# A change to a kernel

A Trainium2 kernel in raw Bass. Each change is traced through the code before it is run; then its result is given, and at the end why.

## The inputs

From the reference program:

~~~python
D_MODEL = 1024
BATCH = 1
SEQ = 256
DEPTH = 2
HEAD_DIM = 64
GROUP_W = D_MODEL // 4
MIX_W = 4 * GROUP_W
DIFF_HEADS = GROUP_W // HEAD_DIM
DIFF_QK_DIM = HEAD_DIM // 2
CONV_W = GROUP_W
CONV_KERNEL = 31
GMLP_HEADS = GROUP_W // HEAD_DIM
GMLP_W = GROUP_W
CHUNK = 128
FOX_HEADS = GROUP_W // HEAD_DIM
FOX_W = GROUP_W
D_FF = ((8 * D_MODEL // 3 + 127) // 128) * 128
Q_BLOCK = 128
N_MOD = 9
EPS = 1e-6
NEG_INF = -1e30
DIFF_Q0 = 0
DIFF_K0 = DIFF_Q0 + DIFF_HEADS * 2 * DIFF_QK_DIM
DIFF_V0 = DIFF_K0 + DIFF_HEADS * 2 * DIFF_QK_DIM
CONV0 = DIFF_V0 + DIFF_HEADS * HEAD_DIM
GMLP0 = CONV0 + 2 * CONV_W
FOX_Q0 = GMLP0 + 2 * GMLP_W
FOX_K0 = FOX_Q0 + FOX_W
FOX_V0 = FOX_K0 + FOX_W
FOX_F0 = FOX_V0 + FOX_W
IN_COLS = FOX_F0 + FOX_HEADS
DIL_GROUPS = ((128, 1), (512, 4), (2048, 16))
HEADS_PER_DIL_GROUP = 4
N_HEADS_A = HEADS_PER_DIL_GROUP * len(DIL_GROUPS)
N_HEADS_B = 6
N_HEADS_C = 6
N_HEADS = N_HEADS_A + N_HEADS_B + N_HEADS_C
MIX_WIDTH = N_HEADS * HEAD_DIM
def setup_inputs(seed=0):
    out = dict(first_inputs(seed))
    for name, value in second_inputs(seed + 1).items():
        if name != "x":
            out[name + "_2"] = value
    return out
def setup_inputs(seed=0):
    import zlib
    import numpy as np
    out = dict(_drawn_inputs(seed))
    spreads = {}
    factors = {'diff_qk_g': 7.763,
     'diff_out_g': 5.028,
     'conv_b': 7.022,
     'conv_norm_g': 5.49,
     'conv_norm_b': 8.0,
     'gmlp_norm_g': 8.0,
     'gmlp_norm_b': 8.0,
     'gmlp_bs': 3.074,
     'fox_qk_g': 8.0}
    for name, (base, spread) in spreads.items():
        noise = np.random.default_rng([zlib.crc32(name.encode()), seed]).standard_normal(out[name].shape)
        drawn = base * np.exp(spread * noise) if base else spread * noise
        out[name] = jnp.asarray(drawn.astype(out[name].dtype))
    for name, factor in factors.items():
        out[name] = (out[name] * factor).astype(out[name].dtype)
    return out
~~~

## The kernel

This version passes the check below. Parts that the changes do not touch are left out, as marked.

~~~python
from contextlib import ExitStack
import math
import numpy as np
import concourse.bass as bass
from concourse import mybir
F32 = mybir.dt.float32
F32R = mybir.dt.float32r
ALU = mybir.AluOpType
ACT = mybir.ActivationFunctionType
AX = mybir.AxisListType
P = 128
D = 1024
S = 256
L = 2
KT = D // P
# ... lines 16 to 20 left out
MOD_TILES = 9 * KT
# ... lines 22 to 24 left out
RING = 4
# ... lines 26 to 28 left out
R_ADA_B, R_NORM_G, R_CONV_B, R_CONV_G, R_CONV_NB = 0, 72, 96, 98, 100
# ... lines 30 to 33 left out
O_BS = O_WST + 512
O_GG = O_BS + 256
# ... lines 36 to 40 left out
    at, parts = {}, []
    def put(name, a):
        at[name] = sum(p.shape[1] for p in parts)
# ... lines 44 to 55 left out
    cos, sin = np.ones((P, S)), np.zeros((P, S))
    for base in (0, 64):
        for half in (0, 8):
# ... lines 59 to 71 left out
    before = (k < q).astype(np.float32)
    before = np.concatenate([before[:P, :], before[P:, P:]], axis=1)
# ... lines 74 to 93 left out
        self.part, self.layer, self.count = "pre", None, {}
    def layers(self, block):
        for layer in range(L):
# ... lines 97 to 99 left out
        self.layer = None
# ... lines 101 to 103 left out
        self.part, self.count = part, {}
# ... lines 105 to 107 left out
    def step(self, mark=None, sem=None, by=1):
        s = sem or self.own
        self.count[s.name] = self.count.get(s.name, 0) + by
        if mark:
            self.plan.marks[self.part, mark] = (s.name, self.part, self.count[s.name])
        return by
# ... lines 114 to 119 left out
    def at(self, mark=None):
        if mark is None:
            return self._value(self.own.name, self.part, self.count.get(self.own.name, 0))
        if not self.old.marks:
            return 1
        for part in PARTS[PARTS.index(self.part)::-1]:
            if (part, mark) in self.old.marks:
                return self._value(*self.old.marks[part, mark])
        raise KeyError(mark)
    def _chunks(self, phase, n, one, two):
        layer = self.layer or 0
# ... lines 131 to 133 left out
    def freed(self, phase, i, before=False):
        return self._chunks(phase, (START[phase] + i) // RING + (1 if before else 2),
                            CHUNKS["one"] // RING, CHUNKS["two"] // RING)
    def arrived(self, phase, i):
        n = START[phase] + i
        y = 2 if phase in TWO else 0
        loads = n // RING + 1 + (y if phase in TWO and n >= START["y"] else 0)
        return 16 * self._chunks(phase, loads, CHUNKS["one"] // RING, CHUNKS["two"] // RING + y)
# ... lines 142 to 151 left out
FF_PARTS = ((0, 6), (6, 6), (12, 5), (17, 5))
DN_PARTS = ((0, 8), (8, 8), (16, 8), (24, 8))
assert sum(n for _, n in FF_PARTS) == FT
# ... lines 155 to 177 left out
Z_UNITS = (("ca", (0, 1), 768, False), ("cg", (2, 3), 1024, False), ("dq", (4,), 0, False), ("dk", (5,), 256, False),
# ... lines 179 to 182 left out
ROTARY = Z2_ORDER[:10]
BEFORE_HEADS = 13
Z2_UNITS = tuple((i, (2 * p, 2 * p + 1) if p < 2 else (p + 2,), 256 * i, 12 <= i < 18) for p, i in enumerate(Z2_ORDER))
# ... lines 186 to 188 left out
Z2_BETWEEN = between_heads()
AFTER_F2, AFTER_DN = ("f1", "z2 0"), ("z2 1", "final")
def slot_of(phase, i):
    return (START[phase] + i) % RING
# ... lines 193 to 209 left out
        self.name, self.kind, self.maps, self.out_tile, self.half = name, kind, maps, out_tile, half
# ... lines 211 to 213 left out
HEADS_TWO = [Head(f"a{j}", "soft", [(4 * g + j, (4 * g + j) // 2, (4 * g + j) // 2, f"window{g}") for g in range(3)],
                  j // 2, j % 2) for j in range(4)]
# ... lines 216 to 224 left out
def place_heads(heads):
    n = {"two banks": 0, "four banks": 0, "stick banks": 0, "tp": 0, "pb": 0, "ps": 0}
    banks = {"two banks": (2, 3), "four banks": (2, 3, 0, 1), "stick banks": (2, 3, 4, 5), "pb": (4, 5)}
    last = {}
    def take(kind, size, frees):
# ... lines 230 to 233 left out
        before = last.get((kind, i))
        last[kind, i] = frees
# ... lines 236 to 256 left out
def build(nc, dram, out, at, old):
    plan = Plan()
    with ExitStack() as ctx:
# ... lines 260 to 263 left out
        bank = ctx.enter_context(nc.psum_tensor("bank", [P, 8, 512], F32))
# ... lines 265 to 268 left out
        hn, hn_lo = sb("hn", KT, S, dtype=F32R), sb("hn_lo", KT, S, dtype=F32R)
        square, square_sum = sb("square", 2, S), sb("square_sum", S)
        rstd = sb("rstd", S)
# ... lines 272 to 276 left out
        norm2 = sb("norm2", 40)
        stat = sb("stat", 4, 16)
        small = sb("small", 64)
# ... lines 280 to 286 left out
        def view(start, *dims):
            n = int(np.prod(dims))
            assert start + n <= ARENA
            v = arena[:, start:start + n]
            names = " ".join(f"d{i}" for i in range(len(dims)))
            if len(dims) == 1:
                return v
            return v.rearrange(f"p ({names}) -> p {names}", **{f"d{i}": d for i, d in enumerate(dims[1:], 1)})
# ... lines 295 to 326 left out
        q2 = view(0, 24, S)
        k2 = view(6144, 12, S)
        v2 = view(9216, 2, MIXW2)
        gates = view(12288, 24, S)
        o2_hi, o2_lo = rounded("o2_hi", 18432, KT, S), rounded("o2_lo", 0, KT, S)
        merged_parts = rounded("merged_parts", 2048, 2, KT, S)
# ... lines 333 to 338 stand in the diff
        ident, ones = tab("ident"), tab("ones")
# ... lines 340 to 345 stand in the diff
        silu_done, relu_done = sem("silu_done"), sem("relu_done")
        parts_done = sem("parts_done")
        weights_rounded, weights_split = sem("weights_rounded"), sem("weights_split")
        weights_free = [sem(f"weights_free_{i}") for i in range(RING)]
        weights_in = [sem(f"weights_in_{i}") for i in range(RING)]
# ... lines 351 to 367 left out
        def _(sp):
# ... lines 369 to 387 left out
            for l in range(L):
                for r, name in ((R_ADA_B, "ada_b"), (R_CONV_B, "conv_b"), (R_CONV_G, "conv_norm_g"),
                                (R_CONV_NB, "conv_norm_b")):
                    src = dram[name][l].rearrange("(k p) -> k p", p=P)
# ... lines 392 to 517 left out
        def _(pe):
# ... lines 519 to 619 left out
            def merged_product(i):
                q, outs = split_slot("wo", i), [bank[:, 2 * (i % 2) + c, 0:S] for c in range(2)]
                for half in range(2):
# ... lines 623 to 635 left out
                    last.then_inc(weights_used, eng.step(f"used wo {i}" if half else f"half used wo {i}", weights_used))
            def norm_sum(n):
                pe.wait_ge(vector_done, eng.at(f"added {n} 5"))
                mm(norm_total, ones, square_sum[:], start=True, stop=False)
                for k in (6, 7):
# ... lines 641 to 646 stand in the diff
                for j in range(4):
                    js = slice(j * P, (j + 1) * P)
                    last = mm(bank[:, 7, col + j:col + j + 1], ada_acc[:, n % 2, js], ones[:, 0:1], start=True, stop=True)
# ... lines 650 to 669 left out
            def ada_turn(c):
                pe.wait_ge(scalar_done, eng.at(f"ada row {c}"))
                col = ada_column(c)
# ... lines 673 to 690 left out
            def ffn(s, layer, following):
                for p in range(PAIRS):
                    for r in range(2):
                        b = bank[:, 2 * (p % 2) + r].rearrange("p (c s) -> p c s", c=2)
                        free = ((silu_done, f"{s} hi {p - 2}") if r else (parts_done, f"{s} gated {p - 2}"),)
                        product(s + "in", (2 * p + r,), (b[:, 0], b[:, 1]), first=s if p == r == 0 else None,
                                free=free if p >= 2 else ())
# ... lines 698 to 709 left out
            def scores(hd, q, k, maps=(0, 1)):
                for m, (qi, ki, _, _) in enumerate(hd.maps):
                    if m not in maps:
                        continue
                    sbk, free = hd.sb[m]
# ... lines 715 to 727 left out
            def turned(hd, q, k, tile):
# ... lines 729 to 737 left out
                for m in range(len(hd.pb)):
                    pb, free = hd.pb[m]
# ... lines 740 to 744 left out
            def outputs(heads, i, v, tt):
# ... lines 746 to 750 left out
                for m in range(n):
                    for hd in pair:
                        pe.wait_ge(scalar_done, eng.at(f"copied {hd.name} {m}"))
                    for late in range(2):
                        for hd in pair:
                            rows = slice(64 * hd.half, 64 * hd.half + 64)
                            col = hd.maps[m][2] * P + 64 * hd.half
# ... lines 758 to 762 left out
            def attention(heads, q_of, tile, tt, filler, scored=0):
                for i in range(len(heads) + STEPS_AFTER):
                    if scored <= i < len(heads):
                        scores(heads[i], *q_of(heads[i])[:2])
                    filler(i, 0)
                    if i < len(heads) and len(heads[i].maps) == 3:
                        scores(heads[i], *q_of(heads[i])[:2], maps=(2,))
                    filler(i, 1)
                    due = [j for j, hd in enumerate(heads) if j + lag(heads, j) + 1 == i and hd.half]
                    for j in due:
                        if len(heads[j].ps) == 3:
                            outputs(heads, j, q_of(heads[j])[2], tt)
                    for j, hd in enumerate(heads):
                        if j + lag(heads, j) == i:
                            turned(hd, *q_of(hd)[:2], tile)
                    for j in due:
                        if len(heads[j].ps) < 3:
                            outputs(heads, j, q_of(heads[j])[2], tt)
            for layer in eng.layers("one"):
# ... lines 782 to 791 left out
                def z_unit(i):
                    name, chunks, _, tm = Z_UNITS[i]
                    b = bank[:, i % 4].rearrange("p (c s) -> p c s", c=2)
                    product("z", chunks, (b[:, 0], b[:, 1]), token_major=tm,
                            first="z" if i == 0 else None,
                            free=(z_free[name],) if name in z_free else ())
# ... lines 798 to 831 left out
                def between(i, rest):
# ... lines 833 to 847 left out
                    if i == 10:
                        pe.wait_ge(scalar_done, eng.at("od rstd"))
                        mixed_product(0, MIX_EARLY, {4: "mix parts 4", 2: "mix parts 2"})
                attention(HEADS_ONE, lambda hd: (qd, kd, vd) if hd.kind == "diff" else (qf, kf, vf),
                          tile1, turned1, between, scored=1)
                mixed_product(0, (0, 1, 6, 7), {0: "mix parts 0", 6: "heads d0 2", 7: "heads d0 3"})
                for i in range(1, 4):
                    mixed_product(i)
# ... lines 856 to 874 stand in the diff
                def filler(i, rest):
                    for p, half in Z2_BETWEEN[i][1:] if rest else Z2_BETWEEN[i][:1]:
                        z2_unit(p, (half,))
                    if not rest:
# ... lines 879 to 885 stand in the diff
                    q = split_slot("y", i)
                    half_ready("y", i, 0)
                    if i >= 2:
                        pe.wait_ge(vector_done, eng.at(f"merged parts {i - 2}"))
# ... lines 890 to 896 stand in the diff
                            ws = slice(c * P, (c + 1) * P)
                            for k in range(k0, k0 + nk):
                                if c == 0 and k == 4:
                                    half_ready("y", i, 1)
                                last = terms(b[:, c], w_hi[:, q, k, ws], w_lo[:, q, k, ws], o2_hi[:, k], o2_lo[:, k],
                                             False, k == k0, k == k0 + nk - 1)
                                if c == 1 and k == 3:
                                    last.then_inc(weights_used, eng.step(f"half used y {i}", weights_used))
                        if br == 1:
                            last.then_inc(tensor_done, eng.step(f"y {i}"))
                    last.then_inc(weights_used, eng.step(f"used y {i}", weights_used))
                for i in range(4):
                    merged_product(i)
                for i in range(16):
                    b = bank[:, i % 4].rearrange("p (c s) -> p c s", c=2)
                    product("up", (i,), (b[:, 0], b[:, 1]), first=None if i else "up",
                            free=((parts_done, f"up split {i - 4}"),) if i >= 4
# ... lines 914 to 945 left out
        def _(act):
# ... lines 947 to 964 left out
            def round_half(phase, i, half):
                r, q = slot_of(phase, i), split_slot(phase, i)
                k0, n = halves(phase, i)[half]
                act.wait_ge(weights_used, eng.split_chunk(phase, i) * 2 + half + 1)
                f(w_hi[:, q, half * 4:half * 4 + n], ring[:, r, k0:k0 + n], ACT.Copy).then_inc(weights_rounded, 1)
            def round_chunk(phase, i):
                act.wait_ge(weights_in[slot_of(phase, i)], eng.arrived(phase, i))
                for half in range(2):
                    round_half(phase, i, half)
            def round_to(phase, n):
                for i in range(ahead[0], n + 1):
                    round_chunk(phase, i)
                ahead[0] = max(ahead[0], n + 1)
# ... lines 978 to 980 left out
            def take_squares(n, ks):
                for k in ks:
                    act.wait_ge(vector_done, eng.at(f"h {n} {k}"))
                    if k >= 3:
                        act.wait_ge(vector_done, eng.at(f"added {n} {k - 2}"))
                    f(square[:, k % 2] if k else norm_rstd, h[:, k], ACT.Square) \
                        .then_inc(scalar_done, eng.step(f"square {n} {k}"))
            def norm_root(n, dst=norm_rstd, scale=-0.5):
                act.wait_ge(tensor_done, eng.at(f"sum {n}"))
# ... lines 990 to 1003 stand in the diff
                for k in range(KT):
                    act.wait_ge(vector_done, eng.at(f"normed k {n} {k}"))
                    if shift is None:
                        i = f(hn[:, k, :], normed[:, k % 2], ACT.Copy)
                    else:
                        i = f(hn[:, k, :], normed[:, k % 2], ACT.Identity, bias=mod[:, shift + k:shift + k + 1])
                    i.then_inc(scalar_done, eng.step(f"hi {n} {k}"))
                    for at_k, half in late:
                        if k == at_k:
                            if half == 0:
                                act.wait_ge(weights_in[slot_of(phase, 1)], eng.arrived(phase, 1))
                            round_half(phase, 1, half)
            def squares_and_norm(n, phase, shift=None):
                round_chunk(phase, 0)
                act.wait_ge(weights_in[slot_of(phase, 1)], eng.arrived(phase, 1))
                round_half(phase, 1, 0)
                take_squares(n, (6, 7))
                if phase[0] == "z":
                    round_half(phase, 1, 1)
                    norm(n, phase, shift)
                else:
                    norm(n, phase, shift, late=((4, 1),))
            def ffn(s, following):
                functions("silu_and_others")
                for p in range(PAIRS):
# ... lines 1029 to 1033 left out
                    for i in (2 * p + 2, 2 * p + 3):
                        if i < 2 * PAIRS:
                            round_chunk(s + "in", i)
                        else:
                            round_chunk(s + "out", i - 2 * PAIRS)
                    act.wait_ge(vector_done, eng.at(f"{s} mult {p}"))
                    f(gated[:, 2 * p:2 * p + 2, 0, :], bank[:, 2 * j].rearrange("p (c s) -> p c s", c=2), ACT.Copy) \
                        .then_inc(silu_done, eng.step(f"{s} hi {p}", silu_done))
                functions(ln_exp)
                for i in range(2, 16):
# ... lines 1044 to 1049 stand in the diff
                f(qs[:, j], bank[:, b], ACT.Square).then_inc(scalar_done, eng.step(f"{name} squares"))
            def group_rstd(name, b, j, width, after=None):
                act.wait_ge(tensor_done, eng.at(f"{name} sum"))
                if after:
                    act.wait_ge(vector_done, eng.at(after))
                f(rr[:, j], bank[:, b], ACT.Ln, bias=eps, scale=1.0 / width).then_inc(scalar_done, eng.step())
                act.wait_ge(scalar_done, eng.at())
                f(rr[:, j], rr[:, j], ACT.Exp, scale=-0.5).then_inc(scalar_done, eng.step(f"{name} rstd"))
            def exps(hd, tile):
# ... lines 1059 to 1071 left out
                scale = 32 ** -0.5 if hd.kind == "diff" else 1.0
# ... lines 1073 to 1094 left out
            def attention(heads, tile, tt, between, after):
                for i in range(len(heads) + STEPS_AFTER):
                    if i < len(heads):
                        exps(heads[i], tile)
                    between(i)
                    for j, hd in enumerate(heads):
                        if j + lag(heads, j) == i:
                            copies(hd, tile, tt)
                    after(i)
# ... lines 1104 to 1111 left out
            for layer in eng.layers("one"):
# ... lines 1113 to 1168 left out
                def between(i):
# ... lines 1170 to 1187 left out
                    if i == 8:
# ... lines 1189 to 1191 left out
                        for j in range(2):
                            f(mix[:, 2 + j, :], cd[:, j, :], ACT.Silu,
                              bias=par[:, R_CONV_NB + j:R_CONV_NB + j + 1],
                              scale=par[:, R_CONV_G + j:R_CONV_G + j + 1]) \
# ... lines 1196 to 1207 left out
                take_squares("f2", (2, 3))
                round_chunk("f2in", 0)
                take_squares("f2", (4, 5))
                act.wait_ge(weights_in[slot_of("f2in", 1)], eng.arrived("f2in", 1))
                round_half("f2in", 1, 0)
                take_squares("f2", (6, 7))
# ... lines 1214 to 1238 stand in the diff
                        copy_out(p)
                round_to("z2", BEFORE_HEADS + 3)
                def between(i):
                    for p, half in Z2_BETWEEN[i + 1] if i + 1 < len(Z2_BETWEEN) else ():
                        if half == 0:
                            round_to("z2", p + 2)
                def after(i):
# ... lines 1246 to 1250 left out
                    if i == len(Z2_BETWEEN) - 3:
                        round_chunk("y", 0)
                    if i == len(Z2_BETWEEN) - 2:
                        gate(0)
# ... lines 1255 to 1262 stand in the diff
                attention(HEADS_TWO, tile2, turned2, between, after)
                def merged_hi(i):
                    act.wait_ge(vector_done, eng.at(f"merged {i}"))
                    f(merged_parts[:, 0, 2 * i:2 * i + 2],
                      bank[:, 3 * (i % 2)].rearrange("p (c s) -> p c s", c=2), ACT.Copy) \
                        .then_inc(scalar_done, eng.step(f"merged hi {i}"))
# ... lines 1269 to 1272 left out
                act.wait_ge(weights_in[slot_of("y", 3)], eng.arrived("y", 3))
# ... lines 1274 to 1280 left out
                round_chunk("wo", 1)
                merged_hi(3)
                for i in range(4):
                    if i < 2:
                        round_chunk("wo", i + 2)
                    if i == 2:
# ... lines 1287 to 1293 stand in the diff
                norm_root("up", rstd[:], -1.0)
                for i in range(16):
                    act.wait_ge(weights_used, eng.at(f"used up {i}"))
                    if i >= 2:
                        act.wait_ge(vector_done, eng.at(f"up squared {i - 2}"))
                    f(act_tmp[:, i % 2], bank[:, i % 4], ACT.Relu).then_inc(relu_done, eng.step(f"up relu {i}", relu_done))
                    if i < 14:
                        round_chunk("up", i + 2)
                    else:
                        round_chunk("dn", i - 14)
                    act.wait_ge(vector_done, eng.at(f"up squared {i}"))
                    f(up2[:, 2 * i:2 * i + 2, 0, :], bank[:, i % 4].rearrange("p (c s) -> p c s", c=2), ACT.Copy) \
                        .then_inc(relu_done, eng.step(f"up hi {i}", relu_done))
                for i in range(2, 16):
# ... lines 1308 to 1313 stand in the diff
            f(roots, bank[:, 4, 0:2], ACT.Ln, bias=eps, scale=1.0 / D).then_inc(scalar_done, eng.step())
            act.wait_ge(scalar_done, eng.at())
            f(roots, roots, ACT.Exp, scale=-0.5).then_inc(scalar_done, eng.step())
# ... lines 1317 to 1326 left out
        def _(dve):
            eng = Engine(dve, vector_done, plan, old)
            tt, ts, stt = dve.tensor_tensor, dve.tensor_scalar, dve.scalar_tensor_tensor
            def col(t, i):
                return t[:, i:i + 1]
# ... lines 1332 to 1339 left out
            def ada_sum(layer, c):
# ... lines 1341 to 1344 left out
                part, turned_ = bank[:, 5 + c % 2], bank[:, 6 - c % 2]
# ... lines 1346 to 1368 left out
            def modulation(layer, first, last):
                if layer == first == 0:
                    dve.wait_ge(ada_reduced, 2)
                    dve.wait_ge(tensor_done, eng.at("first ada 3"))
                    sums = bank[:, 7, MOD_TILES:MOD_TILES + last]
                else:
                    place = 4 * ada_place(first // 4)
                    sums = ada_folded[:, place:place + last - first]
# ... lines 1377 to 1405 left out
            def scale_norm(n, gains, shift=None):
                dve.wait_ge(vector_done, eng.at())
                dve.wait_ge(scalar_done, eng.at(f"rstd {n}"))
                for k in range(KT + 1):
                    if k < KT:
                        if k >= 2:
                            dve.wait_ge(vector_done, eng.at())
                        stt(normed[:, k % 2], h[:, k, :], gains(k), norm_rstd,
                            ALU.mult, ALU.mult) \
                            .then_inc(vector_done, eng.step(f"normed k {n} {k}"))
                    if k:
                        dve.wait_ge(scalar_done, eng.at(f"hi {n} {k - 1}"))
                        if shift is None:
                            i = tt(hn_lo[:, k - 1, :], normed[:, (k - 1) % 2], hn[:, k - 1, :], ALU.subtract)
                        else:
                            i = stt(hn_lo[:, k - 1, :], normed[:, (k - 1) % 2], col(mod, shift + k - 1),
                                    hn[:, k - 1, :], ALU.add, ALU.subtract)
                        i.then_inc(vector_done, eng.step(f"split {n} {k - 1}"))
# ... lines 1424 to 1429 stand in the diff
                    if (s, p) == ("f2", 9):
                        ada_fold(layer, 2)
# ... lines 1432 to 1439 left out
                    dve.wait_ge(weights_used, eng.at(f"used {s}in {2 * p + 1}"))
# ... lines 1441 to 1451 left out
                for g in range(4):
# ... lines 1453 to 1455 left out
                    if g:
                        add_squares(following, g - 1)
                    for c in range(2):
                        k = 2 * g + c
                        if c == 0:
                            dve.wait_ge(tensor_done, eng.at(f"{s} out {g}"))
                        else:
# ... lines 1463 to 1468 stand in the diff
                    t, sp_ = tile[:, hd.tp[0][0]], tile[:, hd.tp[1][0]]
                    if hd.tp[1][1]:
                        dve.wait_ge(tensor_done, eng.at(hd.tp[1][1]))
                    dve.wait_ge(scalar_done, eng.at(f"ln {hd.name}"))
                    stt(sp_, bank[:, hd.sb[0][0], 0:SCW], 0.0, t, ALU.max, ALU.add) \
# ... lines 1474 to 1525 left out
            def pair_out(heads, i, dst):
# ... lines 1527 to 1530 left out
                b, mark = bank[:, 6 + hd.pair % 2, 0:S], f"heads {heads[0].name} {hd.pair}"
# ... lines 1532 to 1537 left out
            def conv_taps(n):
                for j in range(tap[0], min(tap[0] + n, CONV_K)):
                    if j:
                        dve.wait_ge(vector_done, eng.at())
                    for i in range(2):
                        w = col(par, O_CW + 2 * j + i)
                        src = yp[:, i, j:j + S]
                        part = bank[:, 7, i * S:(i + 1) * S]
# ... lines 1546 to 1551 left out
            def attention(heads, tile, dst, filler, scored=0):
                for i in range(len(heads) + STEPS_AFTER):
                    three = i < len(heads) and len(heads[i].maps) == 3
                    if scored <= i < len(heads):
                        maxima(heads[i], tile, (0, 1) if three else (0, 1, 2))
                    for j, hd in enumerate(heads):
                        if j + 1 == i:
                            scaling(hd, tile)
                    if three:
                        maxima(heads[i], tile, (2,))
                    for j in range(len(heads)):
                        if j + lag(heads, j) + 1 == i:
                            pair_out(heads, j, dst)
                    filler(i)
            for layer in eng.layers("one"):
# ... lines 1567 to 1656 left out
                gain, shift = par[:, O_GG:O_GG + 256], par[:, O_GG + 256:O_GG + 512]
# ... lines 1658 to 1668 left out
                bias = par[:, O_BS:O_BS + 256].rearrange("p (i o t) -> p i o t", i=2, o=1)
# ... lines 1670 to 1703 left out
                for i in range(4):
                    if i:
                        add_squares("f2", i - 1)
                    for c in range(2):
# ... lines 1708 to 1710 left out
                        else:
                            dve.wait_ge(weights_used, eng.at(f"used o {i}"))
# ... lines 1713 to 1715 left out
                scale_norm("f2", lambda k: col(der, 16 + k), 48)
                ffn("f2", 64, layer, AFTER_F2[layer])
            for layer in eng.layers("two"):
                if layer == 0:
# ... lines 1720 to 1728 stand in the diff
                    rot = bank[:, 5 + n % 2].rearrange("p (c s) -> p c s", c=2)
                    half = i % 6 == 4
# ... lines 1731 to 1733 left out
                    tt(by_cos[:, 0:t], src[:, 0:t], cosb[:, 0:t], ALU.mult) \
                        .then_inc(vector_done, eng.step(None if half else f"by cos {i}"))
                    dve.wait_ge(vector_done, eng.at())
                    tt(rot[:, 0:t], rot[:, 0:t], sinb[:, 0:t], ALU.mult).then_inc(vector_done, eng.step())
                    dve.wait_ge(vector_done, eng.at())
                    if i < 6:
# ... lines 1740 to 1746 stand in the diff
                            ts(dst[:, 0:t, m], rot[:, 0:t], tab("in64_eighth", 1, m), None, ALU.mult) \
                                .then_inc(vector_done, eng.step(f"rotated {i}" if m else None))
# ... lines 1749 to 1760 stand in the diff
                    merged = bank[:, 3 * (i % 2)].rearrange("p (c s) -> p c s", c=2)
                    t = act_tmp[:, 0].rearrange("p (c s) -> p c s", c=2)
                    for br in range(3):
                        if br == 2:
                            dve.wait_ge(weights_used, eng.at(f"used y {i}"))
                        b = bank[:, 3 * (i % 2) + br].rearrange("p (c s) -> p c s", c=2)
                        g = gates[:, 8 * br + 2 * i:8 * br + 2 * i + 2, :]
                        tt(t if br else merged, b, g, ALU.mult).then_inc(vector_done, eng.step())
# ... lines 1769 to 1773 left out
                    dve.wait_ge(scalar_done, eng.at(f"merged hi {i}"))
                    tt(merged_parts[:, 1, 2 * i:2 * i + 2], merged, merged_parts[:, 0, 2 * i:2 * i + 2], ALU.subtract) \
                        .then_inc(vector_done, eng.step(f"merged parts {i}"))
                for i in range(4):
                    if i:
                        add_squares("up", i - 1)
                    for c in range(2):
                        k = 2 * i + c
                        if c == 0:
                            dve.wait_ge(tensor_done, eng.at(f"wo {i}"))
                        else:
# ... lines 1785 to 1801 stand in the diff
                    dve.wait_ge(relu_done, eng.at(f"up hi {i}"))
                    two = slice(2 * i, 2 * i + 2)
                    tt(up2[:, two, 1, :], bank[:, i % 4].rearrange("p (c s) -> p c s", c=2), up2[:, two, 0, :],
                       ALU.subtract).then_inc(parts_done, eng.step(f"up split {i}", parts_done))
                for g in range(4):
                    if g:
                        add_squares(AFTER_DN[layer], g - 1)
                    for c in range(2):
                        k = 2 * g + c
                        if c == 0:
                            dve.wait_ge(tensor_done, eng.at(f"dn out {g}"))
                        else:
# ... lines 1814 to 1819 stand in the diff
                                .then_inc(vector_done, eng.step(f"weighted {k}"))
            eng._close()
    return plan
def kernel(**inputs):
    import concourse.bacc as bacc
    from concourse.bass_utils import run_bass_kernel_spmd
    table, at = constant_tables()
    arrays = {name: np.ascontiguousarray(inputs[name]) for name in IN_NAMES}
    arrays["constants"] = table
    def program(old):
        nc = bacc.Bacc("TRN2", target_bir_lowering=False, num_devices=1)
        dram = {n: nc.dram_tensor(f"in_{n}", a.shape, mybir.dt.from_np(a.dtype), kind="ExternalInput").ap()
# ... lines 1832 to 1834 left out
    _, counted = program(Plan())
    nc, _ = program(counted)
    r = run_bass_kernel_spmd(nc, [{f"in_{n}": a for n, a in arrays.items()}], core_ids=[0])
    return r.results[0]["out_0"]
~~~

## The check

Each version is built for the chip and then run in the instruction-level simulator with its race detector on. The run must end, and the outputs must be finite and agree with the reference within bounds. A version can fail by a data race, a semaphore race, a deadlock, NaN or inf, wrong values, a read of memory that it has not written, or a refusal by the build. The simulator fills memory that was never written with NaN and refuses most reads of bytes that still belong to an earlier tile.

## Change 1, to the kernel above

~~~diff
--- before.py
+++ after.py
@@ -333,6 +333,7 @@
         up2 = rounded("up2", 0, 32, 2, S)
         tile2, turned2 = view(20480, SLOTS, SCW), view(20480 + SLOTS * SCW, SLOTS, SCW)
         by_cos = view(20480, 2, S)
+        cos_by_rstd, sin_by_rstd = view(20992, S), view(21248, S)
         result, result_rows = view(16384, KT, S), view(0, 2, D)
         def tab(name, n=P, off=0):
             return const[:, at[name] + off:at[name] + off + n]
@@ -340,6 +341,8 @@
         norm_total, norm_rstd = bank[:, 4, 0:S], bank[:, 4, S:2 * S]
         normed = bank[:, 5:7, 0:S]
         eps = tab("eps", 1)
+        token_total, token_rstd = bank[:, 7, 0:2], small[:, 52:54]
+        by_token = rstd.rearrange("p (o s) -> p o s", o=1).to_broadcast([P, 2, S])
         tensor_done, scalar_done = sem("tensor_done"), sem("scalar_done")
         vector_done, pool_done = sem("vector_done"), sem("pool_done")
         weights_used = sem("weights_used")
@@ -641,6 +644,13 @@
                     pe.wait_ge(scalar_done, eng.at(f"square {n} {k}"))
                     last = mm(norm_total, ones, square[:, k % 2], start=False, stop=(k == 7))
                 last.then_inc(tensor_done, eng.step(f"sum {n}"))
+            def norm_tokens(n):
+                sums = (square_sum, square[:, 0], square[:, 1])
+                for i, squares in enumerate(sums):
+                    for t in range(2):
+                        last = mm(token_total[:, t:t + 1], squares[:, t * P:(t + 1) * P], ones[:, 0:1],
+                                  start=i == t == 0, stop=i == 2 and t == 1, skip_group_check=True)
+                last.then_inc(tensor_done, eng.step(f"tokens {n}"))
             def ada_reduce(layer, c):
                 n, col = ada_sums(layer, c), ada_column(c)
                 pe.wait_ge(ada_summed, n + 1)
@@ -856,19 +866,24 @@
                 norm_sum("f2")
                 ffn("f2", layer, AFTER_F2[layer])
             for layer in eng.layers("two"):
-                norm_sum(f"z2 {layer}")
+                def copied_by(i):
+                    return (scalar_done if 12 <= i < 18 else vector_done, f"z2 out {i}")
                 def freed_by(p):
                     i = Z2_UNITS[p][0]
-                    return (vector_done, f"by cos {i}") if i in ROTARY else (scalar_done, f"z2 out {i}")
+                    return (vector_done, f"by cos {i}") if i in ROTARY else copied_by(i)
                 def z2_unit(p, part=(0, 1)):
                     _, chunks, _, tm = Z2_UNITS[p]
                     b = (bank[:, p % 4] if p < BEFORE_HEADS else bank[:, p % 2]).rearrange("p (c s) -> p c s", c=2)
                     before = p - (4 if p <= BEFORE_HEADS else 2)
                     product("z2", chunks, (b[:, 0], b[:, 1]), token_major=tm, part=part,
-                            free=(freed_by(before),) if before >= 0 and 0 in part else (),
+                            free=(freed_by(before),) if before >= 0 and 0 in part
+                            else ((vector_done, f"h z2 {layer} {4 if layer else 6}"),) if p == 0 else (),
                             first=f"z2 {layer}" if p == 0 else None)
                 for p in range(BEFORE_HEADS):
                     z2_unit(p)
+                    if p == 0:
+                        norm_sum(f"z2 {layer}")
+                        norm_tokens(f"z2 {layer}")
                 pe.wait_ge(vector_done, eng.at(f"rotated {ROTARY[-1]}"))
                 pe.wait_ge(scalar_done, eng.at("z2 out 14"))
                 pe.wait_ge(vector_done, eng.at("unseen in parts"))
@@ -879,7 +894,8 @@
                         return
                     for unit, step in ((15, 5), (16, 9), (5, 11), (11, 11), (17, 13)):
                         if step == i:
-                            pe.wait_ge(scalar_done, eng.at(f"z2 out {unit}"))
+                            by, mark = copied_by(unit)
+                            pe.wait_ge(by, eng.at(mark))
                 attention(HEADS_TWO, lambda hd: (q2, k2, v2), tile2, turned2, filler)
                 y_parts = (("a", 0, 2), ("b", 2, 3), ("c", 5, 3))
                 for i in range(4):
@@ -890,7 +906,7 @@
                     for br, (_, k0, nk) in enumerate(y_parts):
                         if i == 0:
                             if br == 1:
-                                pe.wait_ge(scalar_done, eng.at("z2 out 29"))
+                                pe.wait_ge(vector_done, eng.at("z2 out 29"))
                             pe.wait_ge(vector_done, eng.at(f"heads a0 {(1, 4, 7)[br]}"))
                         b = bank[:, 3 * (i % 2) + br].rearrange("p (c s) -> p c s", c=2)
                         for c in range(2):
@@ -990,14 +1006,14 @@
                 f(rstd[:], norm_total, ACT.Ln, bias=eps, scale=1.0 / D).then_inc(scalar_done, eng.step())
                 act.wait_ge(scalar_done, eng.at())
                 f(dst, rstd[:], ACT.Exp, scale=scale).then_inc(scalar_done, eng.step(f"rstd {n}"))
-            def weigh_up(ks, gain_at):
+            def weigh(n, ks, gain_at):
                 for k in ks:
-                    act.wait_ge(vector_done, eng.at(f"h up {k}"))
+                    act.wait_ge(vector_done, eng.at(f"h {n} {k}"))
                     if k >= 2:
-                        act.wait_ge(vector_done, eng.at(f"split up {k - 2}"))
+                        act.wait_ge(vector_done, eng.at(f"split {n} {k - 2}"))
                     gain = norm2[:, gain_at + k:gain_at + k + 1]
                     f(normed[:, k % 2], h[:, k], ACT.Identity, scale=gain).then_inc(scalar_done, eng.step())
-                    f(hn[:, k, :], h[:, k], ACT.Identity, scale=gain).then_inc(scalar_done, eng.step(f"hi up {k}"))
+                    f(hn[:, k, :], h[:, k], ACT.Identity, scale=gain).then_inc(scalar_done, eng.step(f"hi {n} {k}"))
             def norm(n, phase, shift=None, begun=False, late=()):
                 if not begun:
                     norm_root(n)
@@ -1044,6 +1060,8 @@
                     round_chunk(s + "out", i)
                     if i in (5, 9, 13):
                         take_squares(following, (i // 2 - 2, i // 2 - 1))
+                        if following == "z2 0":
+                            weigh(following, (i // 2 - 2, i // 2 - 1), 0)
             def squares(name, b, j, i):
                 round_to("z", i + 1)
                 act.wait_ge(weights_used, eng.at(f"used z {i}"))
@@ -1214,25 +1232,30 @@
                 norm("f2", "f2in", 48, late=((4, 1),))
                 ffn("f2", AFTER_F2[layer])
             for layer in eng.layers("two"):
-                squares_and_norm(f"z2 {layer}", "z2")
+                round_chunk("z2", 0)
+                act.wait_ge(weights_in[slot_of("z2", 1)], eng.arrived("z2", 1))
+                round_half("z2", 1, 0)
+                weigh(f"z2 {layer}", (6, 7), 8 * layer)
+                take_squares(f"z2 {layer}", (6, 7))
+                round_half("z2", 1, 1)
                 ahead[0] = 2
+                round_to("z2", 3)
+                norm_root(f"z2 {layer}")
+                f(rstd[:], rstd[:], ACT.Exp, scale=-0.5).then_inc(scalar_done, eng.step(f"rstd by token {layer}"))
+                act.wait_ge(tensor_done, eng.at(f"tokens z2 {layer}"))
+                f(token_rstd, token_total, ACT.Ln, bias=eps, scale=1.0 / D).then_inc(scalar_done, eng.step())
+                act.wait_ge(scalar_done, eng.at())
+                f(token_rstd, token_rstd, ACT.Exp, scale=-0.5).then_inc(scalar_done, eng.step())
+                act.wait_ge(scalar_done, eng.at())
                 def copy_out(p):
                     i, chunks, _, _ = Z2_UNITS[p]
+                    if not 12 <= i < 18:
+                        return
                     act.wait_ge(weights_used, eng.at(f"used z2 {chunks[-1]}"))
                     b = bank[:, p % 4] if p < BEFORE_HEADS else bank[:, p % 2]
-                    b = b.rearrange("p (t s) -> p t s", t=2)
-                    if i == 5:
-                        for a in range(2):
-                            f(q2[:, 4 * i:4 * i + 4, :].rearrange("p (t a) s -> p t a s", a=2)[:, :, a], b, ACT.Identity,
-                              scale=tab("in64_eighth", 1, a)).then_inc(scalar_done, eng.step(f"z2 out {i}" if a else None))
-                        return
-                    if i == 11:
-                        dst = k2[:, 10:12, :]
-                    elif i < 18:
-                        dst = v2[:, :, 256 * (i - 12):256 * (i - 11)]
-                    else:
-                        dst = gates[:, 2 * (i - 18):2 * (i - 17), :]
-                    f(dst, b, ACT.Copy).then_inc(scalar_done, eng.step(f"z2 out {i}"))
+                    for t in range(2):
+                        f(v2[:, t, 256 * (i - 12):256 * (i - 11)], b[:, t * S:(t + 1) * S], ACT.Identity,
+                          scale=token_rstd[:, t:t + 1]).then_inc(scalar_done, eng.step(f"z2 out {i}" if t else None))
                 for p in range(BEFORE_HEADS):
                     round_to("z2", Z2_UNITS[p][1][-1] + 1)
                     if Z2_UNITS[p][0] not in ROTARY:
@@ -1255,8 +1278,7 @@
                     if i == len(Z2_BETWEEN) - 1:
                         round_chunk("y", 1)
                 def gate(i):
-                    if i == 2:
-                        act.wait_ge(scalar_done, eng.at("z2 out 29"))
+                    act.wait_ge(vector_done, eng.at(f"z2 out {26 + i}"))
                     for br in range(3):
                         g = gates[:, 8 * br + 2 * i:8 * br + 2 * i + 2, :]
                         f(g, g, ACT.Sigmoid).then_inc(scalar_done, eng.step(f"gate {i}" if br == 2 else None))
@@ -1287,7 +1309,7 @@
                         round_chunk("up", 0)
                     if i < 3:
                         take_squares("up", (2 * i, 2 * i + 1))
-                    weigh_up((2 * i, 2 * i + 1), 16 + 8 * layer)
+                    weigh("up", (2 * i, 2 * i + 1), 16 + 8 * layer)
                     if i == 3:
                         round_chunk("up", 1)
                 take_squares("up", (6, 7))
@@ -1308,6 +1330,8 @@
                     round_chunk("dn", i)
                     if i in (5, 9, 13):
                         take_squares(AFTER_DN[layer], (i // 2 - 2, i // 2 - 1))
+                        if AFTER_DN[layer] == "z2 1":
+                            weigh("z2 1", (i // 2 - 2, i // 2 - 1), 8)
             take_squares("final", (6, 7))
             roots = small[:, 48:50]
             act.wait_ge(tensor_done, eng.at("sum final"))
@@ -1424,6 +1448,11 @@
             def gated_scale(dst, scale_at, gain_at, layer):
                 return stt(der[:, dst:dst + 8], mod[:, scale_at:scale_at + 8], 1.0,
                            par_all[:, layer, gain_at:gain_at + 8], ALU.add, ALU.mult)
+            def weighed(n, g):
+                for k in (2 * g, 2 * g + 1):
+                    dve.wait_ge(scalar_done, eng.at(f"hi {n} {k}"))
+                    tt(hn_lo[:, k, :], normed[:, k % 2], hn[:, k, :], ALU.subtract) \
+                        .then_inc(vector_done, eng.step(f"split {n} {k}"))
             def ffn(s, gate_at, layer, following):
                 for p in range(PAIRS):
                     j = p % 2
@@ -1463,6 +1492,8 @@
                             dve.wait_ge(weights_used, eng.at(f"used {s}out {4 * g + 3}"))
                         stt(h[:, k], bank[:, out_bank(g, c), 0:S], col(der, 24 + k), h[:, k], ALU.mult, ALU.add) \
                             .then_inc(vector_done, eng.step(f"h {following} {k}"))
+                    if following == "z2 0" and g < 3:
+                        weighed(following, g)
             def maxima(hd, tile, maps=(0, 1, 2)):
                 st = stat[:, hd.u % 4]
                 if hd.kind == "stick":
@@ -1720,9 +1751,14 @@
                     for dst, src in ((ident_r, "ident"), (unseen, "before_neg")):
                         dve.tensor_copy(dst[:], tab(src)).then_inc(vector_done, eng.step("unseen in parts"))
                 dve.wait_ge(vector_done, eng.at())
-                scale_norm(f"z2 {layer}", lambda k: col(norm2, 8 * layer + k))
-                cosb = tab("cos", S).rearrange("p (o s) -> p o s", o=1).to_broadcast([P, 2, S])
-                sinb = tab("sin", S).rearrange("p (o s) -> p o s", o=1).to_broadcast([P, 2, S])
+                weighed(f"z2 {layer}", 3)
+                dve.wait_ge(scalar_done, eng.at(f"rstd z2 {layer}"))
+                for dst, src in ((cos_by_rstd, "cos"), (sin_by_rstd, "sin")):
+                    tt(dst, tab(src, S), norm_rstd, ALU.mult).then_inc(vector_done, eng.step())
+                dve.wait_ge(vector_done, eng.at())
+                dve.wait_ge(scalar_done, eng.at(f"rstd by token {layer}"))
+                cosb = cos_by_rstd.rearrange("p (o s) -> p o s", o=1).to_broadcast([P, 2, S])
+                sinb = sin_by_rstd.rearrange("p (o s) -> p o s", o=1).to_broadcast([P, 2, S])
                 for n, i in enumerate(ROTARY):
                     dve.wait_ge(weights_used, eng.at(f"used z2 {Z2_UNITS[n][1][-1]}"))
                     src = bank[:, n % 4].rearrange("p (c s) -> p c s", c=2)
@@ -1740,7 +1776,7 @@
                         dst = q2[:, 4 * i:4 * i + 4, :].rearrange("p (t a) s -> p t a s", a=2)
                         tt(rot[:, 0:t], rot[:, 0:t], by_cos[:, 0:t], ALU.add).then_inc(vector_done, eng.step())
                         for m in range(2 if half else 0):
-                            ts(dst[:, 1, m], src[:, 1], tab("in64_eighth", 1, m), None, ALU.mult) \
+                            stt(dst[:, 1, m], src[:, 1], tab("in64_eighth", 1, m), rstd[:], ALU.mult, ALU.mult) \
                                 .then_inc(vector_done, eng.step(f"by cos {i}" if m else None))
                         dve.wait_ge(vector_done, eng.at())
                         for m in range(2):
@@ -1749,12 +1785,26 @@
                     else:
                         k0 = 2 * (i - 6)
                         if half:
-                            dve.tensor_copy(k2[:, k0 + 1, :], src[:, 1]).then_inc(vector_done, eng.step(f"by cos {i}"))
+                            tt(k2[:, k0 + 1, :], src[:, 1], rstd[:], ALU.mult).then_inc(vector_done, eng.step(f"by cos {i}"))
                         tt(k2[:, k0:k0 + t, :], rot[:, 0:t], by_cos[:, 0:t], ALU.add) \
                             .then_inc(vector_done, eng.step(f"rotated {i}"))
                     dve.wait_ge(vector_done, eng.at())
-                attention(HEADS_TWO, tile2, lambda hd: (o2_hi[:, hd.out_tile, :], o2_lo[:, hd.out_tile, :]),
-                          lambda i: None)
+                def scaled_out(step):
+                    for p, half in Z2_BETWEEN[step]:
+                        i, chunks, _, _ = Z2_UNITS[p]
+                        if half == 0 or 12 <= i < 18:
+                            continue
+                        dve.wait_ge(weights_used, eng.at(f"used z2 {chunks[-1]}"))
+                        b = bank[:, p % 2].rearrange("p (t s) -> p t s", t=2)
+                        if i == 5:
+                            for a in range(2):
+                                stt(q2[:, 4 * i:4 * i + 4, :].rearrange("p (t a) s -> p t a s", a=2)[:, :, a], b,
+                                    tab("in64_eighth", 1, a), by_token, ALU.mult, ALU.mult) \
+                                    .then_inc(vector_done, eng.step(f"z2 out {i}" if a else None))
+                            continue
+                        dst = k2[:, 10:12, :] if i == 11 else gates[:, 2 * (i - 18):2 * (i - 17), :]
+                        tt(dst, b, by_token, ALU.mult).then_inc(vector_done, eng.step(f"z2 out {i}"))
+                attention(HEADS_TWO, tile2, lambda hd: (o2_hi[:, hd.out_tile, :], o2_lo[:, hd.out_tile, :]), scaled_out)
                 for i in range(4):
                     dve.wait_ge(tensor_done, eng.at(f"y {i}"))
                     dve.wait_ge(scalar_done, eng.at(f"gate {i}"))
@@ -1785,17 +1835,13 @@
                             dve.wait_ge(weights_used, eng.at(f"used wo {i}"))
                         tt(h[:, k, :], bank[:, 2 * (i % 2) + c, 0:S], h[:, k, :], ALU.add) \
                             .then_inc(vector_done, eng.step(f"h up {k}"))
-                    for k in (2 * i, 2 * i + 1):
-                        dve.wait_ge(scalar_done, eng.at(f"hi up {k}"))
-                        tt(hn_lo[:, k, :], normed[:, k % 2], hn[:, k, :], ALU.subtract) \
-                            .then_inc(vector_done, eng.step(f"split up {k}"))
-                rstd_2 = rstd.rearrange("p (o s) -> p o s", o=1).to_broadcast([P, 2, S])
+                    weighed("up", i)
                 for i in range(16):
                     dve.wait_ge(relu_done, eng.at(f"up relu {i}"))
                     if i == 0:
                         dve.wait_ge(scalar_done, eng.at("rstd up"))
                     both = bank[:, i % 4].rearrange("p (c s) -> p c s", c=2)
-                    tt(both, both, rstd_2, ALU.mult).then_inc(vector_done, eng.step())
+                    tt(both, both, by_token, ALU.mult).then_inc(vector_done, eng.step())
                     dve.wait_ge(vector_done, eng.at())
                     tt(bank[:, i % 4], act_tmp[:, i % 2], bank[:, i % 4], ALU.mult) \
                         .then_inc(vector_done, eng.step(f"up squared {i}"))
@@ -1814,6 +1860,8 @@
                             dve.wait_ge(weights_used, eng.at(f"used dn {4 * g + 3}"))
                         tt(h[:, k], bank[:, 2 * (g % 2) + c, 0:S], h[:, k], ALU.add) \
                             .then_inc(vector_done, eng.step(f"h {AFTER_DN[layer]} {k}"))
+                        if c and layer == 0 and g < 3:
+                            weighed("z2 1", g)
                         if layer + 1 == L:
                             dve.wait_ge(vector_done, eng.at())
                             ts(result[:, k], h[:, k], col(norm2, 32 + k), None, ALU.mult) \
~~~

### Trace

1. Hunks in order.
- Views `cos_by_rstd` and `sin_by_rstd` at arena 20992 and 21248. `token_total` is bank 7 columns 0:2, `token_rstd` is `small[:, 52:54]`, and `by_token` is a broadcast of `rstd`.
- PE: `norm_tokens`, six matmuls into bank 7. `z2_unit(0)` moves ahead of `norm_sum`, with a new `free`. Waits on `z2 out` move to `vector_done` outside units 12..17.
- ACT: `weigh_up` becomes `weigh(n, ...)`, also called in the f2 and dn output phases. The z2 head is rewritten, `copy_out` keeps only units 12..17, and `gate` waits on vector marks.
- DVE: `weighed` replaces `scale_norm` for z2. Rotary uses scaled tables, and `scaled_out` becomes the attention filler.

2. Arena. `by_cos` covers 20480..20992, cos 20992..21248, sin 21248..21504. `o2_hi` ends at 18432+2048 = 20480. `tile2` overlaps the new views. PE starts the heads only after `rotated {ROTARY[-1]}`, so nothing fills `tile2` from scores before the last read of cos and sin. Earlier users ended before `rstd z2`. Closed.

3. Does `weigh` overwrite `hn` while PE still reads it? At i=5 it waits `h z2 0 0`, which follows PE's output group 0. PE completes matmuls in program order, as the Trainium skill's TensorE page says, so the input products are done. In dn, "up" has likewise finished. Closed.

4. Can the early `weigh` and `weighed` deadlock?
- First trip: DVE g=0 writes h 0 and 1, then waits `hi 0` and `hi 1`. ACT at i=5 takes squares 0 and 1 and weighs 0 and 1, needing no split.
- Middle: at g=1 DVE adds squares 0,1 and writes h 2,3. ACT at i=9 needs `added 1`, then `split 0` and `split 1`, both issued by DVE before g=1.
- Later: i=13 needs `added 2`, `added 3`, `split 2` and `split 3`, all issued before DVE waits `hi 4`.
- Last: h 6 and 7 fall to `weigh(..., (6, 7), ...)` and `weighed(..., 3)`; split 4 and 5 came in g=2.

No cycle. `normed` sits in banks 5 and 6, and each reuse waits on the split two back.

5. Is `norm2` loaded when ACT first reads it in part one? Its load is left out. The printed head of part "two" contains no wait for it, though the passing code used it there, so the load wait lies earlier. ACT's first new read follows `h z2 0 0`, late in part one. No fault is visible.

6. `z2_unit(0)` in bank 0. For layer 1, dn group 2, c=0 uses bank 2*(2%2)+0 = 0 with k=4, matching `h z2 1 4`; group 3 uses banks 2 and 3. For layer 0 the mark is k=6. `out_bank` is left out, but eleven pairs end in banks 0 and 1, so an alternation starting at 2 and 3 puts group 3 in 0 and 1. Unit 1 follows `norm_sum`, whose square 7 waits h 7, so banks 0..3 are free.

7. Does moving `norm_sum` stall anything? Unit 0 needs hi and split to 7. ACT issues weigh 6,7, squares 6,7 and the rest of chunk 1 before `round_to("z2", 3)`, which needs unit 0 used. DVE's `weighed(3)` needs only hi 6 and 7. `norm_root` then waits `sum`. No circle.

8. `norm_tokens`. `i == t == 0` holds only on the first matmul, which clears bank 7's bits. The (0,1) matmul finds its column clear and overwrites; the other four add. This is the shared-bank idiom the Trainium skill's PSUM page allows. `square_sum` holds 0..5 and the two squares hold 6 and 7, giving the full sum. ACT reads after `tokens z2`. Attention reuses bank 7 only after heads wait on rotated, itself after `rstd by token`; the token Ln and Exp precede ACT's v copies, and PE waits `z2 out 14`. Ordered.

9. `rstd`: Ln, a wait, Exp into `norm_rstd`, then Exp in place. Only a write after a read lies between the Exps, and no wait orders it. DVE reads `rstd` after `rstd by token`. The next writer is `norm_root("up")`, after all h up. `small[:, 52:54]` lies within 64 columns; its other users are partly left out, with 48:50 visible.

10. Operands and values. `tt(dst, tab, norm_rstd)` has one PSUM input. The new `stt` and `tt` of the rotary units and of `scaled_out` each take one PSUM input with SBUF `rstd`. Rotary units get rstd through cos and sin, half units through `rstd[:]`, units 12..17 through `token_rstd[:, t]`, and 5, 11 and 18..29 through `by_token`. All thirty units are scaled once. Token-major halves t match the old `[P,2,256]` layout.

11. Does `scaled_out` make a circle? DVE step i runs `pair_out`, which waits for PE outputs of step i, then `scaled_out(i)`. PE's fillers of step i come before those outputs and wait for unit p-2 (p-4 for p = 13). Units 13..29 make 34 halves. `Z2_BETWEEN` is left out, but `round_chunk("y", 0)` at step len-3 after rounding one step ahead bounds it. With about one unit per step, p-2 is scaled two steps earlier. The replaced ACT copies had the same place after `copies(i)`. No circle shown.

12. `gate(i)` needs units 18+i, 22+i and 26+i; its wait names 26+i on DVE, last of the three if gates go in ascending order. `gate(0)` at len-2 needs DVE to finish unit 26, whose weights are already rounded. No cycle.

13. Who frees bank 0 for y branch 0? Unit 28 (p=28, bank 0) is now read by DVE, while branch 0 waits only `half_ready` and `heads a0 1`; the wait on 29 comes at branch 1. Formerly ACT's rounding of y 0 followed its copy of 28, an order now lost. A remaining path would be DVE work on head 15 at step 16, if there is any; later PE work on that head presumably follows it. If unit 28 falls at step 15 or earlier, as an even spread of 34 halves over steps 0..16 gives, that path would cover it. At step 16 or later it would be unordered. The placement and the head waits are left out.

14. Forecast: no printed line proves a failure. The riskiest access is y branch 0 writing bank 0 after `scaled_out` reads unit 28, probably covered by the path through head 15. If that order is missing, the failure would be a data race. A pass is the likelier result.

Verdict before the run: it passes the check (chance of passing: 73 in 100).

### Result

The version failed with a data race.

~~~text
PsumBankConflict: PSUM bank conflict (core 0): PE WRITE(bank) and the earlier DVE READ(bank) both use PSUM bank 0, partitions 0-31, and nothing orders them: the earlier instruction is DVE instruction #1342 and engine PE is only synchronized with DVE instructions through #1339.
Prior Instruction I-24678 : DVE TensorTensor wait:S[weights_used]>=434 out=[dt.float32@arena_set+17408:[[25088, 128], [1, 512]]] in=[dt.float32@bank_set:[[4096, 128], [1, 512]], dt.float32@rstd_set:[[256, 128], [0, 2], [1, 256]]] op=AluOpType.mult  update:S[vector_done]++1
Current Instruction I-13081 :  PE Matmult wait:S[vector_done]>=1120 out=[dt.float32@bank_set:[[4096, 128], [1, 256]]] in=[dt.float32r@o2_hi_55_set:[[2048, 128], [1, 256]], dt.float32r@w_hi_set:[[4096, 128], [1, 128]]] start_tensor_calc=True stop_tensor_calc=False tile_size=(128, 128) tile_position=(0, 0) 
~~~

## Trying a fix

Step 13 found this fault: DVE #1342 writes arena 17408, which is gates row 20 and hence unit 28, while PE is synchronized only through #1339. Branch 0 needs its own wait on `z2 out 28`; branch 1 keeps 29.

~~~diff
--- before.py
+++ after.py
@@ -906,6 +906,6 @@
                     for br, (_, k0, nk) in enumerate(y_parts):
                         if i == 0:
-                            if br == 1:
-                                pe.wait_ge(vector_done, eng.at("z2 out 29"))
+                            if br < 2:
+                                pe.wait_ge(vector_done, eng.at(f"z2 out {28 + br}"))
                             pe.wait_ge(vector_done, eng.at(f"heads a0 {(1, 4, 7)[br]}"))
                         b = bank[:, 3 * (i % 2) + br].rearrange("p (c s) -> p c s", c=2)
~~~

Branch 0 then writes bank 0 only after DVE has read unit 28, and branch 1 keeps its order behind unit 29 in bank 1. PE issues both units before the y products, and DVE waits for y only after all of `scaled_out`, so no circle arises. The remaining risk is a fault later in the run, in the wo, up or dn phases or layer 1, which the first stop hid. A pass is likely. Chance of passing: 84 in 100.

The patched version passed the check.

The run confirms that one wait on `z2 out 28` removes the reported race, and the check found no second fault behind it; the patched version was not run on a chip. Where units 28 and 29 stand in the fillers rests on `Z2_ORDER` and `Z2_BETWEEN`, which are left out; that no circle arises is borne out by the run, which ended. The patch cures the fault and keeps the whole change. It gives up only the start of branch 0 before that read, which was unsafe. Moving the wait on `z2 out 29` ahead of branch 0 would likely serve too, but would make branch 0 wait for unit 29 as well.

## Why change 1 failed

The rule is the Trainium skill's PSUM page: two engines on one bank and quadrant must be ordered by a semaphore. Before the change the reader was an ACT copy, and ACT's own queue order, through the rounding that PE waits for in `half_ready`, likely protected it.

On a chip an overlap raises PSUM_COLLISION and spoils reads, and the write could also overwrite unread data. Not run there.

The trace in hindsight. Step 13 reached the right place: "branch 0 waits only `half_ready` and `heads a0 1`". It then set the gap aside with an assumed path, "later PE work on that head presumably follows it", and an assumed "even spread of 34 halves over steps 0..16". No printed line gives that spread, and the run shows that the read of unit 28 was not covered.

The printed code gave reason for doubt. `attention` calls `filler(i)` last in each DVE step, after `scaling` and `pair_out`, so a unit scaled late is not covered by that step's head work. The code before the change also needed an explicit wait for `z2 out 29` at branch 1, a sign that the heads do not order the last units. The change moved the reads of both units to DVE and moved the wait for 29 to `vector_done`, but gave branch 0 no such wait for 28. The patched version adds it.

The claim that ACT's rounding of y 0 "followed its copy of 28" was likewise inferred, not shown. Step 14 rightly named the access and a data race, but ranked a pass above it.

To carry over. When a PSUM bank's reader moves to another engine, look for an order from the new read to the bank's next use by another engine: a wait on the new engine's semaphore that counts the read, or a chain of waits through a third engine. An order that came only from the old engine's queue does not move with the read.
